# A change to a kernel

A Trainium2 kernel in raw Bass. Each change is traced through the code before it is run; then its result is given, and at the end why.

## The inputs

From the reference program:

~~~python
D_MODEL = 2048
BATCH = 1
SEQ = 256
DEPTH = 1
N_HEADS = 16
Q_LORA_RANK = 512
KV_LORA_RANK = 512
QK_NOPE_DIM = 128
QK_ROPE_DIM = 64
V_HEAD_DIM = 128
ROPE_THETA = 10000.0
ATTN_WIDTH = N_HEADS * V_HEAD_DIM
Q_BLOCK = 128
POOL_WIDTH = D_MODEL // 2
POOL_WINDOWS = (2, 4, 8, 16)
POOL_GROUPS = len(POOL_WINDOWS)
POOL_GROUP_DIM = POOL_WIDTH // POOL_GROUPS
N_MEM = 256
MEM_HEADS = 4
MEM_HEAD_DIM = D_MODEL // MEM_HEADS
D_FF = 5632
CONV_WIDTH = 3
EPS = 1e-6
IN_SIZES = (Q_LORA_RANK, KV_LORA_RANK, QK_ROPE_DIM, POOL_WIDTH, D_MODEL, D_MODEL)
D_IN = Q_LORA_RANK + KV_LORA_RANK + QK_ROPE_DIM + POOL_WIDTH + 2 * D_MODEL
kernel_name = "hybrid_mla_pool_memxattn_convffn"
_drawn_inputs = setup_inputs
def setup_inputs(seed: int = 0) -> dict:
    key = jax.random.key(seed)
    ks = iter(jax.random.split(key, 40))
    L = DEPTH
    def w(shape, fan_in):
        return jax.random.normal(next(ks), shape, jnp.float32) * fan_in ** -0.5
    def gain(shape):
        return 1.0 + 0.05 * jax.random.normal(next(ks), shape, jnp.float32)
    x = jax.random.normal(next(ks), (BATCH, SEQ, D_MODEL), jnp.float32)
    mem = jax.random.normal(next(ks), (BATCH, N_MEM, D_MODEL), jnp.float32)
    offset = jax.random.randint(next(ks), (BATCH, 1), 0, 4096, jnp.int32)
    positions = (offset + jnp.arange(SEQ, dtype=jnp.int32)[None, :]).astype(jnp.int32)
    return {
        "x": x,
        "mem": mem,
        "positions": positions,
        "g_mix_pre": gain((L, D_MODEL)),
        "w_in": w((L, D_MODEL, D_IN), D_MODEL),
        "g_q_a": gain((L, Q_LORA_RANK)),
        "w_q_b": w((L, Q_LORA_RANK, N_HEADS * (QK_NOPE_DIM + QK_ROPE_DIM)), Q_LORA_RANK),
        "g_kv_a": gain((L, KV_LORA_RANK)),
        "w_kv_b": w((L, KV_LORA_RANK, N_HEADS * (QK_NOPE_DIM + V_HEAD_DIM)), KV_LORA_RANK),
        "w_attn_br": w((L, ATTN_WIDTH, D_MODEL), ATTN_WIDTH),
        "w_pool_grp": w((L, POOL_GROUPS, POOL_GROUP_DIM, POOL_GROUP_DIM), POOL_GROUP_DIM),
        "pool_scale": gain((L, POOL_WIDTH)),
        "w_pool_br": w((L, POOL_WIDTH, D_MODEL), POOL_WIDTH),
        "w_mix_out": w((L, D_MODEL, D_MODEL), D_MODEL),
        "g_mix_post": gain((L, D_MODEL)),
        "g_mem_pre": gain((L, D_MODEL)),
        "g_mem_kv": gain((L, D_MODEL)),
        "w_mem_q": w((L, D_MODEL, D_MODEL), D_MODEL),
        "w_mem_kv": w((L, D_MODEL, 2 * D_MODEL), D_MODEL),
        "w_mem_o": w((L, D_MODEL, D_MODEL), D_MODEL),
        "g_mem_post": gain((L, D_MODEL)),
        "g_ffn_pre": gain((L, D_MODEL)),
        "w_ffn_in": w((L, D_MODEL, 2 * D_FF), D_MODEL),
        "conv_w": w((L, CONV_WIDTH, 2 * D_FF), CONV_WIDTH),
        "conv_b": 0.01 * jax.random.normal(next(ks), (L, 2 * D_FF), jnp.float32),
        "w_ffn_out": w((L, D_FF, D_MODEL), D_FF),
        "g_ffn_post": gain((L, D_MODEL)),
    }
def setup_inputs(seed=0):
    import zlib
    import numpy as np
    out = dict(_drawn_inputs(seed))
    spreads = {}
    factors = {'g_q_a': 7.245, 'g_kv_a': 4.976, 'conv_b': 7.934, 'pool_scale': 7.794}
    for name, (base, spread) in spreads.items():
        noise = np.random.default_rng([zlib.crc32(name.encode()), seed]).standard_normal(out[name].shape)
        drawn = base * np.exp(spread * noise) if base else spread * noise
        out[name] = __import__('jax').numpy.asarray(drawn.astype(out[name].dtype))
    for name, factor in factors.items():
        out[name] = (out[name] * factor).astype(out[name].dtype)
    return out
~~~

## The kernel

This version passes the check below. Parts that the changes do not touch are left out, as marked.

~~~python
from contextlib import ExitStack
import numpy as np
import concourse.bass as bass
from concourse import mybir
ALU = mybir.AluOpType
ACT = mybir.ActivationFunctionType
AX = mybir.AxisListType
F32 = mybir.dt.float32
F32R = mybir.dt.float32r
I32 = mybir.dt.int32
P = 128
NEG = -1.0e30
THETA = 10000.0
EPS = 1e-6
# ... lines 15 to 23 left out
def hybrid_layer(nc, a, out, x3_spill):
    S, D = a["x"].shape[1:]
    TT = S // P
# ... lines 27 to 35 left out
    KF = DFF // P
    NC = 512
    ND = D // NC
    NF = DFF // NC
# ... lines 40 to 59 left out
    V_FIN = V_MO + ND * 8
    V_FOUT = V_FIN + 2 * NF * 8
# ... lines 62 to 66 left out
    def pair_units(p, groups, kinds, ku=KF // 2):
        forms = iter([(p, g, f) for g in range(groups) for f in FORMS])
        plain = iter([(p, k, c) for c in range(2) for k in range(2 * groups, ku)])
# ... lines 70 to 85 left out
    FOUT = PAIR0 + PAIR1
    NU = len(FOUT)
    START = (0, len(PAIR0), NU)
# ... lines 89 to 97 left out
    U_FIN = U_MO + ND
    U_FOUT = U_FIN + 1
# ... lines 100 to 107 left out
    N_X, N_Q, N_C, N_MEM, N_Y1, N_X2, N_Y2, N_X3, N_Y3 = range(9)
# ... lines 109 to 129 left out
    def sem(name):
        return ctx.enter_context(nc.semaphore(name))
# ... lines 132 to 139 left out
    part = sb(ctx, "part", [P, 9, TT, 4])
    ssq = sb(ctx, "ssq", [P, 9, TT])
    var = sb(ctx, "var", [P, 9, TT])
    std = sb(ctx, "std", [P, 9, TT])
    rstd = sb(ctx, "rstd", [P, 9, TT])
# ... lines 145 to 202 left out
    memv, memv_words = sb_two(memp, "memv", [P, TT, D])
# ... lines 204 to 214 left out
    gT = sb(ffn, "gT", [P, 2, KF, S], F32R)
    rtok = sb(ffn, "rtok", [P, S])
    dump = sb(ffn, "dump", [P, NC])
# ... lines 218 to 223 left out
    y3 = sb(tail, "y3", [P, TT, D])
    last_in = ExitStack()
    x3 = sb(last_in, "x3", [P, TT, D])
# ... lines 227 to 234 left out
    sb(sums, "y3_stays", [P, TT, D])
# ... lines 236 to 244 left out
    gpost3 = asum[:, :, :, :].rearrange("p m j s -> p (m j s)")
# ... lines 246 to 253 left out
    psum = ctx.enter_context(nc.psum_tensor("bank", [P, 8, 512], F32))
    bank = [psum[:, i, :] for i in range(8)]
# ... lines 256 to 260 left out
    gate = (acc[0], sc[1])
    FIRST = ((0, 4), (2, 6))
    MQ_FIRST = ((2, 6), (0, 2), (6, 0), (2, 6))
    MOUT_FIRST = (6, 2, 0, 2)
    w_loaded = [sem(f"w_loaded{s}") for s in range(RAW_SLOTS)]
    w_first, w_third, x_first, hi_half, x_lo0 = (sem(n) for n in (
        "w_first", "w_third", "x_first", "hi_half", "x_lo0"))
    hi_done, lo_done, w_used = sem("hi_done"), sem("lo_done"), sem("w_used")
    acc0_ready = sem("acc0_ready")
    acc_out = [sem("acc0_out"), sem("acc1_out")]
    t_filled, t_hi, t_out = sem("t_filled"), sem("t_hi"), sem("t_out")
    at_filled, at_out = sem("at_filled"), sem("at_out")
# ... lines 273 to 278 stand in the diff
    rope_step, trig_ok, abs_ok, rope_ok, ang_ok = (sem(n) for n in (
        "rope_step", "trig_ok", "abs_ok", "rope_ok", "ang_ok"))
    z_ok, q_filled, q_copied_out, q_sum, k_filled, k_copied_out, k_sum = (sem(n) for n in (
        "z_ok", "q_filled", "q_copied_out", "q_sum", "k_filled", "k_copied_out", "k_sum"))
    s_filled, s_max, s_nmax, s_exp, s_rsum, s_norm = (sem(n) for n in (
        "s_filled", "s_max", "s_nmax", "s_exp", "s_rsum", "s_norm"))
    mp_ok, kpe_zero, kpe_copied = sem("mp_ok"), sem("kpe_zero"), sem("kpe_copied")
    mrg_mul, mrg_ok = sem("mrg_mul"), sem("mrg_ok")
    mem_ok, keys_filled, keys_copied, keys_sum = (sem(n) for n in (
        "mem_ok", "keys_filled", "keys_copied", "keys_sum"))
    mem_in, x_again, gpost_in = sem("mem_in"), sem("x_again"), sem("gpost_in")
    y_gained, res_done = sem("y_gained"), sem("res_done")
    m_filled, m_max, m_nmax, m_exp, m_rsum, m_norm = (sem(n) for n in (
        "m_filled", "m_max", "m_nmax", "m_exp", "m_rsum", "m_norm"))
    mpT_filled, mpT_hi, mpT_out = sem("mpT_filled"), sem("mpT_hi"), sem("mpT_out")
    mq_filled, mq_copied, mq_sum, mq_hi, mq_lo, mscale_ok = (sem(n) for n in (
        "mq_filled", "mq_copied", "mq_sum", "mq_hi", "mq_lo", "mscale_ok"))
    kv_hi, kv_lo = sem("kv_hi"), sem("kv_lo")
    spill, x3_in, stored = sem("spill"), sem("x3_in"), sem("stored")
    ga_filled, conv_step, gconv, uconv, gelu_ok, f_mul, f_hi, f_lo = (sem(n) for n in (
        "ga_filled", "conv_step", "gconv", "uconv", "gelu_ok", "f_mul", "f_hi", "f_lo"))
    half_out, sum_step, rdiag_ok, r_filled, r_out = (sem(n) for n in (
        "half_out", "sum_step", "rdiag_ok", "r_filled", "r_out"))
    b_loaded = [sem(f"b_loaded{h}") for h in range(2 * RAW_SLOTS)]
    mb_loaded = [sem(f"mb_loaded{h}") for h in range(2 * RAW_SLOTS)]
    mf_added, mxs_step, mxs_full, mxs_hi, mxs_lo, mix_copied, mix_step = (sem(n) for n in (
        "mf_added", "mxs_step", "mxs_full", "mxs_hi", "mxs_lo", "mix_copied", "mix_step"))
    vb_loaded = [sem(f"vb_loaded{h}") for h in range(2 * RAW_SLOTS)]
    vf_added, vxs_step, vxs_full, vxs_hi, vxs_lo, vq_copied, v_step = (sem(n) for n in (
        "vf_added", "vxs_step", "vxs_full", "vxs_hi", "vxs_lo", "vq_copied", "v_step"))
    f_added, xs_step, xs_full, xs_hi, xs_lo, q_copied, y_step = (sem(n) for n in (
        "f_added", "xs_step", "xs_full", "xs_hi", "xs_lo", "q_copied", "y_step"))
# ... lines 311 to 314 left out
    def normed(n, t=TT - 1):
        return n + 1 + (t if n in (N_Y2, N_Y3) else 0) + (1 if n > N_Y2 else 0)
# ... lines 317 to 327 left out
        both = whi[:, v % AHEAD, 0:8 * ROPE].rearrange("p (k n) -> p k n", n=2 * ROPE)
        src = raw[:, (v // 2) % RAW_SLOTS, v % 2, 0:4 * ROPE].rearrange("p (k n) -> p k n", n=ROPE)
        return both[:, :, 0:ROPE], both[:, :, ROPE:2 * ROPE], src
    SQ = {}
    count = 0
    for n, parts in ((N_X, 8), (N_Q, 2), (N_C, 2), (N_MEM, 8), (N_Y1, 8), (N_X2, 8), (N_Y2, 8), (N_X3, 8), (N_Y3, 8)):
        SQ[n] = count
# ... lines 335 to 337 left out
    B11, B21, B12, B22, Q1, Q6, Q5, Q7 = 0, 1, 4, 5, 2, 3, 6, 7
    FREED = {Q6: 1, Q7: 3, Q5: 4, B11: 5, B21: 6, B12: 7, B22: 8}
# ... lines 340 to 372 left out
    HOME, LANDED, FREE, BLOCKS, SUM_OF, _ = plan(FOUT, V_FOUT, 4)
# ... lines 374 to 393 left out
    def _(sp):
        def load(c, cs, src, n, kts=4):
            s = cs % RAW_SLOTS
            if not (isinstance(c, int) and c < RAW_SLOTS):
                sp.wait_ge(lo_done, 2 * c - 2 * RAW_SLOTS + 2)
# ... lines 399 to 446 left out
        def head_load(c, cs, src, n):
            s = cs % RAW_SLOTS
            sp.wait_ge(lo_done, 2 * c - 2 * RAW_SLOTS + 2)
# ... lines 450 to 470 left out
        def until(what, added):
            kind, n = what
            sp.wait_ge(lo_done if kind == "low" else added, n)
# ... lines 474 to 521 left out
        for i, q in enumerate((0, 2, 4, 6, 1, 3, 5, 7)):
            t, o = q % 2, slice(q // 2 * NC, (q // 2 + 1) * NC)
            sp.wait_ge(res_done, 16 + i + 1)
            sp.dma_start(outtok[:, t, o], y3[:, t, o]).then_inc(stored, 16)
        sp.wait_ge(stored, 16 * 8)
    @block.gpsimd
    def _(pool):
# ... lines 529 to 533 left out
        for j in range(HALF):
            last = pool.memset(invf[:, j:j + 1], float(freq[j]))
        last.then_inc(consts_ok, 1)
        pool.memset(kpe[:, :, :], 0.0).then_inc(kpe_zero, 1)
        for g, w in enumerate(WINDOWS):
            pool.memset(pm1[:, g, :], 1.0 / w)
            last = pool.memset(pm0[:, g, w - 1:S], 1.0 / w)
            for t in range(w - 1):
                last = pool.memset(pm0[:, g, t:t + 1], 1.0 / (t + 1))
        last.then_inc(pm_step, 1)
# ... lines 544 to 558 left out
        for b in (0, 2):
            last = pool.affine_select(out=mask[:, b * P:(b + 1) * P], in_=mask[:, b * P:(b + 1) * P],
                                      compare_op=ALU.is_ge, fill=NEG, base=0, pattern=[[-1, P]],
                                      channel_multiplier=1)
            last.then_inc(consts_ok, 1)
        with pool.Fori(0, ND) as i:
            for t in range(TT):
                pool.wait_ge(acc_out[t], U_ATT + 4 * i + 3)
# ... lines 567 to 579 left out
    def _(pe):
        def half(t, vs, lhs, kts, n, u, first, last, to=acc):
            s = vs % AHEAD
            if first and to[t] is acc[t] and not (isinstance(u, int) and u == 0):
                pe.wait_ge(acc_out[t], u)
            for kk, k in enumerate(kts):
                hi, lo = lhs(0, k)[:, t * P:(t + 1) * P], lhs(1, k)[:, t * P:(t + 1) * P]
                wh, wl = whi[:, s, kk * n:(kk + 1) * n], wlo[:, s, kk * n:(kk + 1) * n]
# ... lines 588 to 592 left out
        def unit(v, vs, lhs, kts, n, u, first, last, to=acc):
            pe.wait_ge(lo_done, v + 1)
            mm = half(0, vs, lhs, kts, n, u, first, last, to)
            if last:
                mm.then_inc(acc0_ready, 1)
            half(1, vs, lhs, kts, n, u, first, last, to).then_inc(w_used, 1)
# ... lines 599 to 638 left out
        def products(dst, t, v, lhs, kts, part_, weights, first=False, half_of=(0, 1)):
# ... lines 640 to 645 left out
        for kk in range(2):
# ... lines 647 to 655 left out
            pe.wait_ge((x_lo0, t_out)[kk], 1)
            for t in range(TT):
                products(acc[t], t, V_LAT, lhsA, (0, 1), 1, whi, False, (kk,))
        pe.wait_ge(lo_done, 1)
# ... lines 660 to 669 left out
        pe.wait_ge(lo_done, V_LAT + 2)
# ... lines 671 to 704 left out
        def kpe_unit(v):
            s = (V_KPE + v) % AHEAD
            pe.wait_ge(lo_done, V_KPE + v + 1)
            if v == 0:
                pe.wait_ge(acc_out[0], U_KPE)
# ... lines 710 to 715 left out
        def kpe_turn():
            pe.wait_ge(kpe_copied, 1)
            pe.wait_ge(acc_out[1], U_KPE)
            for t in range(TT):
                mm = pe.transpose(acc[1][:, t * P:(t + 1) * P], kpe_raw[:, t * P:(t + 1) * P], ident[:, :])
            mm.then_inc(acc0_ready, 1)
        for v in range(4):
            kpe_unit(v)
            if v == 0:
                for t in range(TT):
                    pe.wait_ge(acc_out[t], U_POOLIN + 2)
# ... lines 727 to 731 left out
        for g in range(4):
            pe.wait_ge(lo_done, V_GRP + g + 1)
# ... lines 734 to 737 left out
            for j in range(2):
                dst = four[g][:, j * S:(j + 1) * S]
                for c in range(2):
                    o = c * 2 * P + j * P
                    wh, wl = whi[:, s, o:o + P], wlo[:, s, o:o + P]
# ... lines 743 to 762 left out
        def heads_unit(v, vs, part_, k, first_filled):
            s = vs % AHEAD
            pe.wait_ge(lo_done, v + 1)
            for b in range(2):
                for kk in range(2):
                    for j in range(2):
# ... lines 769 to 771 left out
                        pe.matmul(to[:, :], whi[:, s, o:o + P], lat[:, :, kt, :], start=(k == 0 and kk == 0), stop=False)
                        mm = pe.matmul(to[:, 0:S], wlo[:, s, o:o + P], lat[:, 0, kt, :],
                                       start=False, stop=(k == 1 and kk == 1))
# ... lines 775 to 777 left out
        def pair_job(i, m, k):
# ... lines 779 to 803 left out
            if k == 4:
                pe.wait_ge(at_out, f + 3)
                t_wait(T_O + pair)
                for h in range(2):
                    vcol = slice((2 * m + h) * P, (2 * m + h + 1) * P)
# ... lines 809 to 856 left out
        ya_column(0, nothing)
        with pe.Fori(1, ND) as n:
            ya_column(n, merged(n - 1))
        for k in range(8):
            if k < 6 and k % 2 == 0:
                pe.wait_ge(t_out, T_MRG + k + 2)
            if k == 6:
                pe.wait_ge(t_out, T_MRG + 8)
            unit(V_MIX + k, k, lhsA, (2 * k, 2 * k + 1), NC, U_MIX, k == 0, k == 7)
            merged(ND - 1)(k)
        def mem_job(k):
            for f in ((), (), (0,), (1,), (2,), (3,), (4, 5), (6, 7))[k]:
# ... lines 869 to 885 stand in the diff
            dst = bank[{"w11": Q1, "w21": B11, "w22": B12, "f7": B21, "f4": Q5, "f6": Q6, "f5": Q7}[f]]
            for kk in range(2):
                if f == "w11":
                    hi, lo = (x[:, h, 4 * g + kk, 0:P] for h in range(2))
                elif f == "w21":
                    hi, lo = (x[:, h, 4 * g + 2 + kk, 0:P] for h in range(2))
                elif f == "f7":
                    hi, lo = (x[:, h, 4 * g + 2 + kk, P:S] for h in range(2))
                else:
                    hi, lo = (xs[{"f4": 0, "f6": 1, "f5": 2, "w22": 3}[f]][:, h, 2 * g + kk, :] for h in range(2))
                mm = split3(dst, hi, lo, v, kk, opens and kk == 0, closes and kk == 1)
            return mm
        def banks_of(u):
            p, g, f = u
            if f in (0, 1):
                return ((B11, B21), (B12, B22))[f]
            return ({"w11": Q1, "w21": B11, "w22": B12, "f7": B21, "f4": Q5, "f6": Q6, "f5": Q7}[f],)
        def mixed():
            begin = {b: min(n for n in range(NM) if b in banks_of(MIXED[n])) for b in range(8)}
            end = {b: max(n for n in range(NM) if b in banks_of(MIXED[n])) for b in range(8)}
            for n in range(NM):
                u, v = MIXED[n], V_MIXP + n
                pe.wait_ge(lo_done, v + 1)
                if u == (1, 0, "w22"):
                    pe.wait_ge(mxs_lo, 4)
                for b in banks_of(u):
                    if begin[b] == n and b in (B11, B21):
                        pe.wait_ge(acc_out[b], U_MIX + 2)
                    elif begin[b] == n and b in (B12, B22):
                        pe.wait_ge(sq_done, SQ[N_Y1] + 4)
# ... lines 916 to 920 left out
                else:
                    for t, b in enumerate(banks_of(u)):
                        mm = plain(u, v, actA, t, begin[b] == n, end[b] == n)
# ... lines 924 to 933 left out
        def keys_column(n, job):
            first = FIRST[1 - n % 2]
            for k in range(8):
                v = V_MKV + 8 * n + k
                pe.wait_ge(lo_done, v + 1)
                if n == 1 and k == 0:
                    pe.wait_ge(mix_step, 8)
                    pe.wait_ge(sq_done, SQ[N_X2])
# ... lines 942 to 944 left out
                for b in range(2):
# ... lines 946 to 950 left out
                    for kk in range(2):
                        for j in range(2):
                            o = kk * NC + (2 * b + j) * P
                            kt = 2 * k + kk
# ... lines 955 to 965 left out
        def values(p):
# ... lines 967 to 969 left out
            for n in span:
                u, v = VALUES[n], V_VAL + n
                pe.wait_ge(lo_done, v + 1)
                if u == (0, 0, "w22"):
                    pe.wait_ge(vxs_lo, 4)
                for b in banks_of(u):
                    if begin[b] == n and p == 0 and b in (B11, B21, B12, B22):
# ... lines 977 to 1025 left out
        def queries_column(n, job):
            for k in range(8):
                v = V_MQ + 8 * n + k
                pe.wait_ge(lo_done, v + 1)
# ... lines 1030 to 1077 left out
        for k in range(4, 8):
            pe.wait_ge(lo_done, last_v + k + 1)
            mm = half(0, last_v + k, lhs_o, (2 * k, 2 * k + 1), NC, last_u, False, k == 7)
        mm.then_inc(acc0_ready, 1)
# ... lines 1082 to 1085 left out
        def a_fill():
            for t in range(TT):
                pe.wait_ge(acc_out[t], U_FIN + 1)
# ... lines 1089 to 1099 left out
        def turned(v, vs, m, k):
            pe.wait_ge(lo_done, v + 1)
# ... lines 1102 to 1112 left out
        def ffn_turn(i, first):
            for k in range(4 if first else 0, 16):
                v, kts = V_FIN + k, (2 * k, 2 * k + 1)
                if first and k == 4:
# ... lines 1117 to 1121 left out
                    pe.wait_ge(lo_done, v + 1)
# ... lines 1123 to 1125 left out
                elif first and k == 6:
                    pe.wait_ge(t_hi, 2 * (T_X3 + 7) + 2)
                    pe.wait_ge(lo_done, v + 1)
# ... lines 1129 to 1149 left out
        for t in range(TT):
            for k in range(4):
# ... lines 1152 to 1158 left out
                elif (t, k) == (0, 3):
# ... lines 1160 to 1162 left out
                    pe.wait_ge(lo_done, v + 1)
                    mm = products(gate[0], 0, v, lhsA, kts, 0, wlo)
                else:
                    if k % 2 == 0:
                        pe.wait_ge(t_out, f + 1)
                    if t == 0:
                        pe.wait_ge(lo_done, v + 1)
# ... lines 1170 to 1181 left out
        def fout(p, to):
            span = range(START[p], START[p + 1])
            begin = {b: min(n for n in span if b in banks_of(FOUT[n])) for b in range(8)}
            end = {b: max(n for n in span if b in banks_of(FOUT[n])) for b in range(8)}
            for n in range(START[p], to):
                pe.wait_ge(lo_done, V_FOUT + n + 1)
                if FOUT[n] == (0, (KF - 4) // 2, 0):
                    pe.wait_ge(f_lo, 2 * NF)
                if FOUT[n] == (0, 0, "w11"):
                    pe.wait_ge(uconv, 2 * NF)
                if FOUT[n] == (0, 0, "w22"):
                    pe.wait_ge(xs_lo, 4)
                if FOUT[n] == (1, G0, "w22"):
                    pe.wait_ge(xs_lo, 8)
                for b in banks_of(FOUT[n]):
                    if p == 1 and begin[b] == n:
                        if b == Q1:
                            pe.wait_ge(q_copied, 1)
                        else:
                            pe.wait_ge(y_step, FREED[b])
                if FOUT[n][2] in FORMS:
                    b = banks_of(FOUT[n])[0]
                    formed(FOUT[n], V_FOUT + n, gT, XS, begin[b] == n, end[b] == n).then_inc(w_used, 1)
                else:
                    for t, b in enumerate(banks_of(FOUT[n])):
                        mm = plain(FOUT[n], V_FOUT + n, gT, t, begin[b] == n, end[b] == n)
                    mm.then_inc(w_used, 1)
# ... lines 1209 to 1221 stand in the diff
        def hi(v, vs):
            if isinstance(v, int) and v >= N_UNITS:
                return
            c = (vs // 2) % RAW_SLOTS
            turn = v // 8 if isinstance(v, int) else None
            if turn == 0 and v == 2:
                act.wait_ge(w_third, 16)
            else:
                act.wait_ge(w_loaded[c], CHUNK_IN * visits(v))
            if v >= AHEAD:
                act.wait_ge(w_used, v - AHEAD + 1)
            if isinstance(v, int) and V_KPE <= v < V_GRP:
# ... lines 1234 to 1238 left out
        def hi_at(base, i, per, k):
            ks = base + k + AHEAD
            c = (ks // 2) % RAW_SLOTS
            if isinstance(i, int):
                v = ks + per * i
                if v < N_UNITS:
                    hi(v, v)
# ... lines 1246 to 1250 left out
        def evac(u, v, dst, n=None, width=NC, func=ACT.Copy, src=acc):
            if n is not None:
                act.wait_ge(rstd_done, normed(n))
            for t in range(TT):
                if t == 0:
                    act.wait_ge(acc0_ready, u + 1)
                else:
                    act.wait_ge(w_used, v + 1)
                scale = 1.0 if n is None else rstd[:, n, t:t + 1]
                act.activation(dst[t], src[t][:, 0:width], func, scale=scale).then_inc(acc_out[t], 1)
        def square(n, k, src, dst=None, squares=sc[0][:, :]):
            j, t = k // 2, k % 2
            if SQ[n] + k > 0:
                act.wait_ge(sq_done, SQ[n] + k)
            act.activation(squares, src, ACT.Square,
                           accum_out=part[:, n, t, j:j + 1] if dst is None else dst).then_inc(sq_done, 1)
        def root(n):
            act.wait_ge(var_done, normed(n))
            act.activation(std[:, n, :], var[:, n, :], ACT.Sqrt).then_inc(std_done, 1)
        def square_of(n, t):
            act.wait_ge(sq_done, SQ[n] + 6 + t)
            act.activation(sc[0][:, :], acc[t][:, :], ACT.Square,
                           accum_out=part[:, n, t, ND - 1:ND]).then_inc(sq_done, 1)
        def root_of(n, t):
            act.wait_ge(var_done, normed(n, t))
            act.activation(std[:, n, t:t + 1], var[:, n, t:t + 1], ACT.Sqrt).then_inc(std_done, 1)
        def t_split(f, fs, dst, scale=None, ready=None, banks=tr, gains=gcol):
# ... lines 1278 to 1281 left out
            for j in range(2):
                act.activation(dst[j], banks[fs % len(banks)][:, j * S:(j + 1) * S], ACT.Copy,
                               scale=1.0 if scale is None else gains[:, scale + j:scale + j + 1]).then_inc(t_hi, 1)
        def at_copy(f, fs, dst, width=512, parts=P):
# ... lines 1286 to 1289 left out
        act.activation(warm[:, :], ident[:, 0:TT], ACT.Sqrt)
# ... lines 1291 to 1297 left out
        for j in range(2):
            act.activation(actA[:, 0, j, :], four[3 * j][:, 0:S], ACT.Copy,
                           scale=gmix[:, j:j + 1]).then_inc(t_hi, 1)
            if j == 0:
                act.wait_ge(w_first, 16)
            o = slice(j * NC, (j + 1) * NC)
            act.activation(whi[:, 0, o], raw[:, 0, 0, o], ACT.Copy).then_inc((hi_half, hi_done)[j], 1)
        for k in range(1, 4):
            x_split(k)
            hi(k, k)
        act.wait_ge(part_zero, 1)
        for k in range(16):
# ... lines 1310 to 1326 left out
            if k % 8 == 7:
                for t in range(TT):
                    act.wait_ge(acc_out[t], U_LAT + k // 8 + 1)
# ... lines 1330 to 1347 left out
        for k in range(8):
# ... lines 1349 to 1355 left out
            if k == 4:
                act.wait_ge(acc0_ready, U_KPE + 1)
                for t in range(TT):
                    act.activation(kpe_two[:, t, :], acc[1][:, t * P:(t + 1) * P], ACT.Copy,
                                   scale=rstd[:, N_X, t:t + 1]).then_inc(acc_out[t], 1)
# ... lines 1361 to 1379 left out
        def exponentials(pair, h):
            act.wait_ge(s_nmax, 2 * pair + h + 1)
            for t in range(TT):
                pr = prob[:, h, t * P:(2 * t + 1) * P]
                act.activation(pr, pr, ACT.Exp, bias=nmax[:, h, t:t + 1], scale=SCALE,
                               accum_out=ssum[:, h, t:t + 1]).then_inc(s_exp, 1)
# ... lines 1386 to 1428 left out
        def branch_out(u, n, v, dst, y):
            for t in range(TT):
                if t == 0:
                    act.wait_ge(acc0_ready, u + n + 1)
                else:
                    act.wait_ge(w_used, v + 1)
                act.activation(dst[t], acc[t][:, :], ACT.Copy).then_inc(acc_out[t], 1)
                act.wait_ge(acc_out[t], u + n + 1)
                act.wait_ge(sq_done, SQ[y] + 2 * n + t)
                act.activation(sc[0][:, :], dst[t], ACT.Square,
                               accum_out=part[:, y, t, bass.ds(n, 1)]).then_inc(sq_done, 1)
        def prewarm(n):
            act.activation(warm[:, :], var[:, n, :], ACT.Sqrt)
        def column(base, u, n, dst, norm, job, y=None, ahead=()):
# ... lines 1443 to 1477 left out
        def mem_split(k):
# ... lines 1479 to 1483 left out
            if k == 7:
                act.dma_start(gpost, a["g_mix_post"].broadcast_to([P, D])).then_inc(gpost_in, 16)
# ... lines 1486 to 1559 left out
        def mem_head(n):
            def job(k):
# ... lines 1562 to 1568 left out
                if k == 2:
                    act.wait_ge(mscale_ok, 2)
                    act.wait_ge(m_nmax, n + 1)
                    for t in range(TT):
                        act.activation(mp_sb[:, t, :], sc[0][:, t * S:(t + 1) * S], ACT.Exp, bias=mnmax[:, t:t + 1],
                                       scale=mscale[:, 0, t:t + 1], accum_out=msum[:, t:t + 1]).then_inc(m_exp, 1)
# ... lines 1575 to 1614 left out
        def last_head(k):
            if k == 5:
# ... lines 1617 to 1619 left out
                act.dma_start(gpost, a["g_mem_post"].broadcast_to([P, D])).then_inc(gpost_in, 16)
# ... lines 1621 to 1633 left out
        def x3_square(i):
            j, t = X3_ORDER[i]
            act.wait_ge(res_done, x3_at(j, t))
            act.wait_ge(sq_done, SQ[N_X3] + i)
            act.activation(sc[0][:, :], bufX[:, t, j * NC:(j + 1) * NC], ACT.Square,
                           accum_out=part[:, N_X3, t, j:j + 1]).then_inc(sq_done, 1)
# ... lines 1640 to 1642 left out
        act.wait_ge(acc0_ready, U_MO + ND)
# ... lines 1644 to 1662 left out
        def up_hi(i, b):
            act.wait_ge(f_mul, 2 * i + b + 1)
            act.activation(gT[:, 0, bass.ds(4 * i + 2 * b, 2), :], cu[:, 2 * b:2 * b + 2, :],
# ... lines 1666 to 1705 left out
        def f_hi_of(n):
            act.wait_ge(w_used, V_FOUT + n - AHEAD + 1)
            u, s = FOUT[n], (V_FOUT + n) % AHEAD
# ... lines 1709 to 1716 left out
        def y_square(j, t, ready):
            act.wait_ge(y_step, ready)
            act.wait_ge(sq_done, SQ[N_Y3] + 2 * j + t)
            act.activation(dump[:, :], y3[:, t, j * NC:(j + 1) * NC], ACT.Square,
                           accum_out=part[:, N_Y3, t, j:j + 1]).then_inc(sq_done, 1)
        def q_copy(p):
            act.wait_ge(w_used, V_FOUT + FORM_END[p] + 1)
            act.activation(y3[:, 0, 2 * p * NC:(2 * p + 1) * NC], bank[Q1], ACT.Copy).then_inc(q_copied, 1)
        for n in range(NU):
            if n == FORM_END[0] + 1:
                q_copy(0)
            if n + AHEAD < NU:
# ... lines 1729 to 1734 left out
            if n == START[1] - 1:
                y_square(0, 0, 5)
                y_square(0, 1, 6)
            if n - START[1] in (3, 4, 5, 6):
                i = n - START[1] - 3
                xs_split((0, 2, 1, 3)[i], 2 * G0, 2 * G1, 5 + i)
            if n == START[1] + 2:
                y_square(1, 0, 7)
                y_square(1, 1, 8)
            if n == FORM_END[1] + 1:
                act.wait_ge(w_used, V_FOUT + FORM_END[1] + 1)
                act.dma_start(gpost3, a["g_ffn_post"].broadcast_to([P, D])).then_inc(gpost_in, 16)
                act.dma_start(x3[:, :, :], x3_spill.rearrange("(t p) d -> p t d", p=P)).then_inc(x3_in, 16)
                q_copy(1)
            if n == FORM_END[1] + 4:
                y_square(2, 0, 8 + 5)
# ... lines 1751 to 1758 stand in the diff
            c, w = (vs // 2) % RAW_SLOTS, width(vs)
            dve.wait_ge(hi_done, v + 1)
            if isinstance(v, int) and V_KPE <= v < V_GRP:
                his, los, src = kpe_halves(v)
                dve.tensor_tensor(los, src, f32(his), ALU.subtract).then_inc(lo_done, 1)
                return
            dve.tensor_tensor(wlo[:, vs % AHEAD, 0:w], raw[:, c, vs % 2, 0:w], f32(whi[:, vs % AHEAD, 0:w]),
                              ALU.subtract).then_inc(lo_done, 1)
        def lo_at(base, i, per, k):
            v = base + k + AHEAD + i * per
            if isinstance(v, int) and v >= N_UNITS:
                return
            lo(v, base + k + AHEAD if not isinstance(v, int) else v)
        def t_split(f, fs, hi_, lo_, scale=None, banks=tr, gains=gcol):
            dve.wait_ge(t_hi, 2 * f + 2)
            for j in range(2):
                src = banks[fs % len(banks)][:, j * S:(j + 1) * S]
                if scale is None:
                    op = dve.tensor_tensor(lo_[j], src, f32(hi_[j]), ALU.subtract)
                else:
                    op = dve.scalar_tensor_tensor(out=lo_[j], in0=src, scalar=gains[:, scale + j:scale + j + 1],
                                                  in1=f32(hi_[j]), op0=ALU.mult, op1=ALU.subtract)
# ... lines 1781 to 1783 left out
        def sum_of_squares(n, parts, width=D):
            dve.wait_ge(sq_done, SQ[n] + parts)
            dve.tensor_reduce(ssq[:, n, :], part[:, n, :, :], AX.X, ALU.add).then_inc(sum_done, 1)
            dve.wait_ge(sum_done, normed(n))
            dve.tensor_scalar(var[:, n, :], ssq[:, n, :], 1.0 / width, EPS, ALU.mult, ALU.add).then_inc(var_done, 1)
        def norm(n, parts, width=D):
            sum_of_squares(n, parts, width)
            dve.wait_ge(std_done, normed(n))
            dve.reciprocal(rstd[:, n, :], std[:, n, :]).then_inc(rstd_done, 1)
        def latent_norm(n, j):
            dve.wait_ge(rstd_done, normed(n))
            for t in range(TT):
                dve.tensor_scalar(zlat[:, j, t, :], zlat[:, j, t, :], rstd[:, n, t:t + 1], None,
                                  ALU.mult).then_inc(z_ok, 1)
        def variance_of(n, t):
            o = slice(t, t + 1)
            dve.wait_ge(sq_done, SQ[n] + 6 + t + 1)
            dve.tensor_reduce(ssq[:, n, o], part[:, n, o, :], AX.X, ALU.add).then_inc(sum_done, 1)
            dve.wait_ge(sum_done, normed(n, t))
            dve.tensor_scalar(var[:, n, o], ssq[:, n, o], 1.0 / D, EPS, ALU.mult, ALU.add).then_inc(var_done, 1)
        def rstd_of(n, t):
            o = slice(t, t + 1)
            dve.wait_ge(std_done, normed(n, t))
            dve.reciprocal(rstd[:, n, o], std[:, n, o]).then_inc(rstd_done, 1)
            dve.wait_ge(rstd_done, normed(n, t))
        def last_gain(t, y, gain):
            o = slice((ND - 1) * NC, ND * NC)
            dve.tensor_tensor(y[:, t, o], acc[t][:, :], gain[:, o], ALU.mult).then_inc(acc_out[t], 1)
# ... lines 1812 to 1816 left out
        def rotate(xs, ys, first_step, rotations):
            if not isinstance(rotations, int):
                dve.wait_ge(rope_ok, rotations)
            for h, x in enumerate(xs):
                x1, x2 = x[:, :, 0:HALF], x[:, :, HALF:ROPE]
                y1, y2 = ys[h][:, :, 0:HALF], ys[h][:, :, HALF:ROPE]
                dve.tensor_tensor(y1, x1, cosT[:, :, :], ALU.mult)
                dve.tensor_tensor(rope_part(h, 0), x2, sinT[:, :, :], ALU.mult)
                dve.tensor_tensor(y2, x2, cosT[:, :, :], ALU.mult)
                last = dve.tensor_tensor(rope_part(h, 1), x1, sinT[:, :, :], ALU.mult)
            last.then_inc(rope_step, 1)
            dve.wait_ge(rope_step, first_step + 1)
            for h, y in enumerate(ys):
                y1, y2 = y[:, :, 0:HALF], y[:, :, HALF:ROPE]
                dve.tensor_tensor(y1, y1, rope_part(h, 0), ALU.subtract)
                last = dve.tensor_tensor(y2, y2, rope_part(h, 1), ALU.add)
            last.then_inc(rope_ok, 1)
        def rope_part(h, j):
            return ropet[:, j, h * TT * HALF:(h + 1) * TT * HALF].rearrange("p (t c) -> p t c", t=TT)
        dve.memset(part[:, :, :, :], 0.0).then_inc(part_zero, 1)
# ... lines 1837 to 1839 left out
        for j in range(2):
            dve.wait_ge(t_hi, j + 1)
            op = dve.scalar_tensor_tensor(out=actA[:, 1, j, :], in0=four[3 * j][:, 0:S],
                                          scalar=gmix[:, j:j + 1], in1=f32(actA[:, 0, j, :]),
                                          op0=ALU.mult, op1=ALU.subtract)
            op.then_inc((x_lo0, t_out)[j], 1)
        lo(0, 0)
        for k in range(1, 4):
            x_split(k)
            lo(k, k)
        for k in range(16):
# ... lines 1851 to 1854 left out
            if k == 5:
                dve.wait_ge(std_done, normed(N_X))
                dve.reciprocal(rstd[:, N_X, :], std[:, N_X, :]).then_inc(rstd_done, 1)
# ... lines 1858 to 1895 left out
        for t in range(TT):
            dve.wait_ge(acc_out[t], U_KPE + 1)
# ... lines 1898 to 1905 left out
        def row_max(n, h):
# ... lines 1907 to 1911 left out
            dve.tensor_reduce(smax[:, h, 0:1], prob[:, h, 0:P], AX.X, ALU.max).then_inc(s_max, 1)
            dve.wait_ge(s_max, 3 * n + 3)
            dve.tensor_scalar(nmax[:, h, :], smax[:, h, :], -SCALE, None, ALU.mult).then_inc(s_nmax, 1)
        def normalise(n, h):
# ... lines 1916 to 1918 left out
            for t in range(TT):
                o = slice(t * P, (2 * t + 1) * P)
                dve.tensor_scalar(prob[:, h, o], prob[:, h, o], rsum[:, h, t:t + 1], None,
                                  ALU.mult).then_inc(s_norm, 1)
# ... lines 1923 to 1931 left out
        with dve.Fori(0, NQ) as i:
            for k in range(24):
# ... lines 1934 to 1947 left out
                if k in (3, 4):
                    m, pair = k - 3, 2 * i + k - 3
                    if m == 0:
                        for t in range(TT):
                            dve.wait_ge(acc_out[t], U_ATT + 4 * i + 1)
# ... lines 1953 to 1965 left out
        def merge(n):
            def job(k):
                if k == 0:
                    for t in range(TT):
                        dve.wait_ge(acc_out[t], U_YA + n + 1)
                        dve.wait_ge(mp_ok, 2 * ND + 1)
                        y, g, b = (kch[:, t, :], bufX[:, t, bass.ds(n * NC, NC)], bufY[:, t, bass.ds(n * NC, NC)])
                        dve.tensor_tensor(y, y, g, ALU.mult).then_inc(mrg_mul, 1)
# ... lines 1974 to 2022 left out
        def mem_split(k):
            if k in (1, 2):
                mix_sums_lo(k + 1)
            if k == 0:
                norm(N_MEM, 8)
                dve.wait_ge(rstd_done, normed(N_MEM))
                dve.wait_ge(mem_in, 16)
            if k < 4:
                for t in range(TT):
                    o = memv[:, t, k * NC:(k + 1) * NC]
                    dve.tensor_scalar(o, o, rstd[:, N_MEM, t:t + 1], None, ALU.mult).then_inc(mem_ok, 1)
# ... lines 2034 to 2195 left out
        def mem_head(n):
            def job(k):
# ... lines 2198 to 2202 left out
                if k == 1:
# ... lines 2204 to 2207 left out
                    dve.tensor_tensor(mnmax[:, :], mmax[:, :], mscale[:, 1, :], ALU.mult).then_inc(m_nmax, 1)
                if k == 3:
# ... lines 2210 to 2212 left out
                    for t in range(TT):
                        dve.tensor_scalar(mp_sb[:, t, :], mp_sb[:, t, :], mrsum[:, t:t + 1], None,
                                          ALU.mult).then_inc(m_norm, 1)
# ... lines 2216 to 2246 left out
        dve.wait_ge(rstd_done, normed(N_X2))
        for h in range(2):
            dve.tensor_scalar(mscale[:, h, :], rstd[:, N_X2, :], (MSCALE, -MSCALE)[h], None, ALU.mult).then_inc(mscale_ok, 1)
# ... lines 2250 to 2262 left out
        def x3_residual(j, t):
# ... lines 2264 to 2267 left out
            dve.wait_ge(acc_out[t], U_MO + ND)
            dve.scalar_tensor_tensor(out=bufX[:, t, o], in0=bufY[:, t, o], scalar=rstd[:, N_Y2, t:t + 1],
                                     in1=bufX[:, t, o], op0=ALU.mult, op1=ALU.add).then_inc(res_done, 1)
# ... lines 2271 to 2304 left out
        def conv(src, dst, col, first_step, done):
            tile = [(src[j], dst[:, j, :],
                     [ccol[:, c, bass.ds(col + j, 1)] for c in range(4)]) for j in range(2)]
            for x, y, w in tile:
                dve.tensor_scalar(y, x, w[2], w[3], ALU.mult, ALU.add).then_inc(conv_step, 1)
            for j, (x, y, w) in enumerate(tile):
                dve.wait_ge(conv_step, first_step + j + 1)
                dve.scalar_tensor_tensor(out=y[:, 1:S], in0=x[:, 0:S - 1], scalar=w[1], in1=y[:, 1:S],
                                         op0=ALU.mult, op1=ALU.add).then_inc(conv_step, 1)
            for j, (x, y, w) in enumerate(tile):
                dve.wait_ge(conv_step, first_step + j + 3)
                last = dve.scalar_tensor_tensor(out=y[:, 2:S], in0=x[:, 0:S - 2], scalar=w[0], in1=y[:, 2:S],
                                                op0=ALU.mult, op1=ALU.add)
            last.then_inc(done, 1)
        def halves(i, m, b):
# ... lines 2320 to 2324 left out
            dve.tensor_tensor(a, a, rtok[:, :].unsqueeze(1).broadcast_to([P, 2, S]), ALU.mult).then_inc(sum_step, 1)
# ... lines 2326 to 2328 left out
        def up_conv(i, b):
# ... lines 2330 to 2333 left out
            dve.tensor_tensor(u, u, cg[:, 2 * b:2 * b + 2, :], ALU.mult).then_inc(f_mul, 1)
# ... lines 2335 to 2351 left out
        def r_diag():
            dve.wait_ge(rstd_done, normed(N_X3))
            dve.memset(ones, 1.0).then_inc(rdiag_ok, 1)
            for t in range(TT):
                last = dve.tensor_scalar(rdiag[:, t, :], ident[:, :], rstd[:, N_X3, t:t + 1], None, ALU.mult)
            last.then_inc(rdiag_ok, 1)
# ... lines 2358 to 2382 left out
        def f_lo_of(n):
            s = (V_FOUT + n) % AHEAD
            dve.wait_ge(hi_done, V_FOUT + n + 1)
            dve.tensor_tensor(wlo[:, s, :], form_at(FOUT[n]), f32(whi[:, s, :]),
                              ALU.subtract).then_inc(lo_done, 1)
        def f_add(n):
            p, g, f = FOUT[n]
# ... lines 2390 to 2401 left out
        def xs_make(i0, i1, n, batch):
            def x(h, a_, t):
                return f32(gT[:, h, 4 * i0:4 * i1, t * P:(t + 1) * P]).rearrange(
# ... lines 2405 to 2408 left out
            if n == 0:
                dve.wait_ge(w_used, V_FOUT)
# ... lines 2411 to 2437 left out
        def combine(p, n):
            ya, yb = (y3[:, t, 2 * p * NC:(2 * p + 1) * NC] for t in range(TT))
            yc, ye = (y3[:, t, (2 * p + 1) * NC:(2 * p + 2) * NC] for t in range(TT))
            if n == 1:
                dve.wait_ge(q_copied, p + 1)
                op = dve.tensor_tensor(ye, bank[Q6], ya, ALU.add)
            elif n == 2:
                dve.wait_ge(y_step, 8 * p + 1)
                op = dve.tensor_tensor(yc, bank[Q5], ye, ALU.subtract)
            elif n == 3:
                op = dve.tensor_tensor(yb, bank[Q7], ye, ALU.add)
            elif n == 4:
                dve.wait_ge(y_step, 8 * p + 3)
                op = dve.tensor_tensor(ye, bank[Q5], yb, ALU.subtract)
            elif n == 5:
                dve.wait_ge(w_used, V_FOUT + max(LEFT_END[p], FORM_END[p]) + 1)
                op = dve.tensor_tensor(ya, bank[B11], ya, ALU.add)
# ... lines 2455 to 2470 stand in the diff
        for n in range(NU):
# ... lines 2472 to 2477 stand in the diff
                f_add(n + SUM_LEAD)
            if n < 8:
                up_job(NF - 1, n)
            elif n < 15:
                xs_make(0, G0, n - 8, 0)
            if n in (12, 13, 15, 16):
                xs_make(0, G0, 7 + (12, 13, 15, 16).index(n), 0)
            if n == START[1]:
                combine(0, 7)
                combine(0, 8)
                xs_make(G0, G1, 0, 1)
                xs_make(G0, G1, 1, 1)
            if START[1] < n <= START[1] + 5:
# ... lines 2491 to 2496 stand in the diff
        dve.wait_ge(gpost_in, 16 * 3)
# ... lines 2498 to 2517 stand in the diff
    ctx.close()
_INS = ["x", "mem", "positions", "g_mix_pre", "w_in", "g_q_a", "w_q_b", "g_kv_a", "w_kv_b", "w_attn_br",
        "w_pool_grp", "pool_scale", "w_pool_br", "w_mix_out", "g_mix_post", "g_mem_pre", "g_mem_kv", "w_mem_q",
        "w_mem_kv", "w_mem_o", "g_mem_post", "g_ffn_pre", "w_ffn_in", "conv_w", "conv_b", "w_ffn_out", "g_ffn_post"]
def kernel(**inputs):
    import concourse.bacc as _bacc
    from concourse.bass_utils import run_bass_kernel_spmd as _run
    nc = _bacc.Bacc("TRN2", target_bir_lowering=False, num_devices=1)
    arrays, aps = {}, {}
    for name in _INS:
        v = np.ascontiguousarray(inputs[name])
        arrays[f"in_{name}"] = v
# ... lines 2530 to 2536 left out
~~~

## The check

Each version is built for the chip and then run in the instruction-level simulator with its race detector on. The run must end, and the outputs must be finite and agree with the reference within bounds. A version can fail by a data race, a semaphore race, a deadlock, NaN or inf, wrong values, a read of memory that it has not written, or a refusal by the build. The simulator fills memory that was never written with NaN and refuses most reads of bytes that still belong to an earlier tile.

## Change 1, to the kernel above

~~~diff
--- before.py
+++ after.py
@@ -273,6 +273,7 @@
     x_in = [sem(f"x_in{q}") for q in range(ND)]
     gm_in, g_in, c_in, pos_in = sem("gm_in"), sem("g_in"), sem("c_in"), sem("pos_in")
     ident_ok, consts_ok, pm_ok, pm_step = sem("ident_ok"), sem("consts_ok"), sem("pm_ok"), sem("pm_step")
+    left_rests, left_seeded = sem("left_rests"), sem("left_seeded")
     part_zero = sem("part_zero")
     sq_done, sum_done, var_done, std_done, rstd_done = (sem(n) for n in (
         "sq_done", "sum_done", "var_done", "std_done", "rstd_done"))
@@ -869,17 +870,17 @@
                 pe.wait_ge(mem_ok, 2 * (f // 2) + 2)
                 t_fill(T_MEM + f, f, memv_words, 2 * f, four)
         column(V_MIX + 8, U_MIX + 1, lhsA, mem_job)
-        def split3(dst, hi, lo, v, kk, first, last):
+        def split3(dst, hi, lo, v, kk, first, last, seeded=False):
             wh, wl = whi[:, v % AHEAD, kk * NC:(kk + 1) * NC], wlo[:, v % AHEAD, kk * NC:(kk + 1) * NC]
-            pe.matmul(dst, hi, wh, start=first, stop=False)
-            pe.matmul(dst, hi, wl, start=False, stop=False)
-            return pe.matmul(dst, lo, wh, start=False, stop=last)
-        def plain(u, v, x, t, opens, closes):
+            pe.matmul(dst, hi, wh, start=first, stop=False, skip_group_check=seeded)
+            pe.matmul(dst, hi, wl, start=False, stop=False, skip_group_check=seeded)
+            return pe.matmul(dst, lo, wh, start=False, stop=last, skip_group_check=seeded)
+        def plain(u, v, x, t, opens, closes, seeded=False):
             p, kp, c = u
             dst = bank[((B11, B12), (B21, B22))[t][c]]
             for kk in range(2):
                 hi, lo = (x[:, h, 2 * kp + kk, t * P:(t + 1) * P] for h in range(2))
-                mm = split3(dst, hi, lo, v, kk, opens and kk == 0, closes and kk == 1)
+                mm = split3(dst, hi, lo, v, kk, opens and kk == 0, closes and kk == 1, seeded)
             return mm
         def formed(u, v, x, xs, opens, closes):
             p, g, f = u
@@ -1209,13 +1210,23 @@
         pe.wait_ge(f_lo, 2 * NF - 2)
         pe.wait_ge(gconv, 2 * NF)
         fout(0, START[1])
-        fout(1, NU - 4)
+        fout(1, NU - 6)
+        n = NU - 6
+        pe.wait_ge(lo_done, V_FOUT + n + 1)
+        plain(FOUT[n], V_FOUT + n, gT, 0, False, True).then_inc(left_rests, 1)
+        plain(FOUT[n], V_FOUT + n, gT, 1, False, False).then_inc(w_used, 1)
+        n = NU - 5
+        pe.wait_ge(lo_done, V_FOUT + n + 1)
+        plain(FOUT[n], V_FOUT + n, gT, 1, False, True)
+        pe.wait_ge(left_seeded, 1)
+        plain(FOUT[n], V_FOUT + n, gT, 0, False, False, seeded=True).then_inc(w_used, 1)
         for n in range(NU - 4, NU):
             pe.wait_ge(lo_done, V_FOUT + n + 1)
-            mm = plain(FOUT[n], V_FOUT + n, gT, 0, False, n == NU - 1)
+            mm = plain(FOUT[n], V_FOUT + n, gT, 0, False, n == NU - 1, seeded=True)
         mm.then_inc(acc0_ready, 1)
+        pe.wait_ge(left_seeded, 2)
         for n in range(NU - 4, NU):
-            mm = plain(FOUT[n], V_FOUT + n, gT, 1, False, n == NU - 1)
+            mm = plain(FOUT[n], V_FOUT + n, gT, 1, False, n == NU - 1, seeded=True)
         mm.then_inc(w_used, 4)
     @block.scalar
     def _(act):
@@ -1751,8 +1762,17 @@
                 y_square(2, 1, 8 + 6)
         prewarm(N_X3)
         for t in range(TT):
-            y_square(ND - 1, t, 8 + 7 + t)
-            root_of(N_Y3, t)
+            if t == 0:
+                act.wait_ge(acc0_ready, U_FOUT + 1)
+            else:
+                act.wait_ge(w_used, V_FOUT + NU)
+            act.wait_ge(sq_done, SQ[N_Y3] + 6 + t)
+            act.activation(dump[:, :], bank[(B12, B22)[t]], ACT.Square,
+                           accum_out=part[:, N_Y3, t, ND - 1:ND]).then_inc(sq_done, 1)
+            act.wait_ge(var_done, normed(N_Y3, t))
+            act.wait_ge(sq_done, SQ[N_Y3] + 7 + t)
+            act.activation(std[:, N_Y3, t:t + 1], part[:, N_Y3, t, ND - 1:ND], ACT.Sqrt,
+                           bias=var[:, N_Y3, t:t + 1], scale=1.0 / D).then_inc(std_done, 1)
     @block.vector
     def _(dve):
         def lo(v, vs):
@@ -2455,16 +2475,26 @@
             elif n == 6:
                 op = dve.tensor_tensor(yb, bank[B21], yb, ALU.add)
             elif n == 7:
-                if p == 0:
-                    dve.wait_ge(w_used, V_FOUT + START[1])
-                else:
-                    dve.wait_ge(acc0_ready, U_FOUT + 1)
+                dve.wait_ge(w_used, V_FOUT + START[1])
                 op = dve.tensor_tensor(yc, bank[B12], yc, ALU.add)
             else:
-                dve.wait_ge(w_used, V_FOUT + START[p + 1])
                 dve.wait_ge(y_step, 8 * p + 4)
                 op = dve.tensor_tensor(ye, bank[B22], ye, ALU.add)
             op.then_inc(y_step, 1)
+        def seed(t):
+            dve.wait_ge(y_step, 8 + 4)
+            if t == 0:
+                dve.wait_ge(left_rests, 1)
+            else:
+                dve.wait_ge(w_used, V_FOUT + NU - 4)
+            b = bank[(B12, B22)[t]]
+            dve.tensor_tensor(b, b, y3[:, t, 3 * NC:4 * NC], ALU.add).then_inc(left_seeded, 1)
+        def left_variance(t):
+            o = slice(t, t + 1)
+            dve.wait_ge(sq_done, SQ[N_Y3] + 6)
+            dve.tensor_reduce(ssq[:, N_Y3, o], part[:, N_Y3, o, 0:ND - 1], AX.X, ALU.add).then_inc(sum_done, 1)
+            dve.wait_ge(sum_done, normed(N_Y3, t))
+            dve.tensor_scalar(var[:, N_Y3, o], ssq[:, N_Y3, o], 1.0 / D, EPS, ALU.mult, ALU.add).then_inc(var_done, 1)
         for n in range(4, SUM_LEAD):
             if FOUT[n][2] in SUMS:
                 f_add(n)
@@ -2472,6 +2502,8 @@
             if n in (FORM_END[0] + 1, FORM_END[0] + 2):
                 for i in range(3):
                     combine(0, 3 * (n - FORM_END[0] - 1) + i + 1)
+            if n == NU - 6:
+                seed(0)
             if n + AHEAD < NU:
                 f_lo_of(n + AHEAD)
             if n + SUM_LEAD < NU and FOUT[n + SUM_LEAD][2] in SUMS:
@@ -2491,6 +2523,10 @@
                 xs_make(G0, G1, n - START[1] + 1, 1)
             if START[1] + 3 < n <= START[1] + 7:
                 xs_make(G0, G1, n - START[1] + 3, 1)
+            if n == NU - 4:
+                seed(1)
+                for t in range(TT):
+                    left_variance(t)
             if n in (FORM_END[1] + 1, FORM_END[1] + 2):
                 for i in range(3):
                     combine(1, 3 * (n - FORM_END[1] - 1) + i + 1)
@@ -2498,20 +2534,21 @@
         dve.wait_ge(x3_in, 16)
         def out_gain(t):
             o = slice((ND - 1) * NC, ND * NC)
-            dve.wait_ge(y_step, 8 + 7 + t)
-            dve.tensor_tensor(bank[(B12, B22)[t]], y3[:, t, o], gpost3[:, o], ALU.mult).then_inc(acc_out[t], 1)
+            if t == 0:
+                dve.wait_ge(acc0_ready, U_FOUT + 1)
+            else:
+                dve.wait_ge(w_used, V_FOUT + NU)
+            dve.tensor_tensor(y3[:, t, o], bank[(B12, B22)[t]], gpost3[:, o], ALU.mult).then_inc(acc_out[t], 1)
         def out_residual(j, t):
             if j < ND - 1:
                 residual(N_Y3, 2 * j + t, y3, x3, y3, 14)
                 return
             o = slice(j * NC, (j + 1) * NC)
             dve.wait_ge(acc_out[t], U_FOUT + 1)
-            dve.scalar_tensor_tensor(out=y3[:, t, o], in0=bank[(B12, B22)[t]], scalar=rstd[:, N_Y3, t:t + 1],
+            dve.scalar_tensor_tensor(out=y3[:, t, o], in0=y3[:, t, o], scalar=rstd[:, N_Y3, t:t + 1],
                                      in1=x3[:, t, o], op0=ALU.mult, op1=ALU.add).then_inc(res_done, 1)
         for t in range(TT):
-            combine(1, 7 + t)
             out_gain(t)
-            variance_of(N_Y3, t)
             rstd_of(N_Y3, t)
             for j in range(ND):
                 out_residual(j, t)
~~~

### Trace

1. Hunks in order.
- Semaphores `left_rests`, `left_seeded` added.
- `split3` and `plain` gain `seeded`, passed as `skip_group_check`.
- PE tail: `fout(1, NU - 6)`, units NU-6 and NU-5 by hand, then the last four units on B12 (bank 4) and B22 (bank 5), with waits on `left_seeded`.
- ACT tail: squares read B12/B22 directly; `Sqrt` takes `part[..., 3]` with bias `var` and scale 1/D.
- `combine`: cases 7 and 8 now serve only p = 0.
- New DVE helpers `seed`, `left_variance`.
- DVE loop: `seed(0)` at n = NU-6; `seed(1)` and both `left_variance` at n = NU-4.
- DVE tail: `out_gain` reads the bank and writes y3; the last residual reads y3; `combine(1, 7 + t)` and `variance_of` go.

2. PE counts. `w_used` is V_FOUT+NU-6 after `fout`. Unit NU-6 puts it at NU-5 (plus V_FOUT), unit NU-5 at NU-4, and the closing `mm.then_inc(w_used, 4)` at NU. The total is unchanged. `acc0_ready` still gets one increment. The old tail closed only one bank per half over its last four units, so those have c = 1. Whether NU-6 and NU-5 also have c = 1 depends on the left-out part of `pair_units`; no printed line contradicts it.

3. Does accumulation continue over the seed? B12 was opened by an earlier pair-1 unit with start; none of the last six has `opens` true. The Trainium skill's PSUM page says VectorE writes neither set nor clear the written bits, and that a matmul without the first flag adds where the bit is set. A nonzero seed is unsafe only where the bit is clear. Earlier matmuls cover all 512 columns and 128 partitions, so the bits are set and B12 + yc is kept. `stop=True` on unit NU-6 (t=0) and NU-5 (t=1) precedes each VectorE read, and later matmuls carry `skip_group_check`.

4. Are seeds ordered against PE? `seed(0)` waits `left_rests` 1, attached to the last t=0 matmul of NU-6. Meanwhile PE writes B22 for NU-6 and NU-5, another bank. PE waits `left_seeded` 1 before touching B12 again. `seed(1)` waits `w_used` V_FOUT+NU-4, attached after the B22 matmuls of NU-5; PE matmuls complete in program order. PE then works on B12 only, and waits `left_seeded` 2 before B22. Both directions are ordered. The operand mix is one PSUM fp32 input, one SBUF fp32 input and fp32 PSUM output, which VectorE may do.

5. Seed data: `combine(1, 2)` finishes yc at y_step 10, `combine(1, 4)` finishes ye at 12. `dve.wait_ge(y_step, 8 + 4)` covers both. Combines 5 and 6 touch ya and yb only.

6. Can DVE wait on itself? `seed(0)` heads iteration NU-6, and `combine(1, 4)` runs at FORM_END[1]+2 late in its iteration. So FORM_END[1]+2 must be at most NU-7. `left_variance` at NU-4 likewise needs `y_square(2, 1)`, which needs y_step 14. The order of PAIR1 is left out, so FORM_END[1] cannot be computed. The printed ACT line `n == FORM_END[1] + 4` shows only that FORM_END[1] is at most NU-5 if that block is to run. This remains open; nothing printed shows the bad case.

7. Remaining waits, granted step 6. At n = NU-6, low parts through NU-7+AHEAD are issued, so PE can reach NU-6. `f_hi_of(n)` waits `w_used` V_FOUT+n-AHEAD+1. The old tail holds four weight slots before one increment of four, so AHEAD is at least 4. With AHEAD = 4, the high part of NU-1 needs w_used NU-4, from unit NU-5, which needs `left_seeded` 1, given earlier by DVE at NU-6. Then `seed(1)` is met by the same w_used. `left_variance` needs SQ+6 from ACT's `y_square(2, 1)`, which needs y_step 14. PE's wait for `left_seeded` 2 comes after that seed. No cycle is found here.

8. Norm counts: `normed(8, 0)` = 8+1+0+1 = 10 and `normed(8, 1)` = 11; N_X3 ends at 9. `left_variance(0)` raises `sum_done` and `var_done` to 10, the second call to 11. ACT raises `std_done` to 10 and 11, and `rstd_of` waits for those. Each counter has one engine behind it.

9. Values: var = (sum of columns 0 to 2)/D + EPS; `Sqrt` computes part[3]/D + var. That equals the full mean plus EPS. `part[..., 0:ND-1]` is disjoint from column 3, which ACT writes. ACT waits `sq_done` SQ+7+t before reading column 3, and `var_done` before the bias. `dump` is reused only after SQ+6+t. The bias is a [P,1] fp32 operand, which the ScalarE page allows.

10. ACT and DVE at the end: both wait `acc0_ready` U_FOUT+1, then ACT squares B12 while `out_gain(0)` multiplies from B12. The same holds for B22 after w_used NU. Neither waits for the other. The PSUM page says two engines reading one bank at once also collide on the chip, so this is a real hazard of the hardware. Does it become a race in the check? Both are reads, so no order changes the values. The kernel also has `square_of` and `last_gain` as ACT and DVE readers of `acc[t]`, but the call order of the second is left out, so that does not settle it. As a data race between accesses, read against read has no writer. The Trainium skill does not say whether the simulator reports it; it stays a residual risk.

11. Overwrites in y3: `out_gain` writes column 3 after `seed(t)` read it. The path seed → `left_seeded` → PE → `acc0_ready`/`w_used` → DVE orders them. ACT no longer reads column 3 of y3. The last residual waits `acc_out[t]` U_FOUT+1, which is raised once per t as before. Columns 0 to 2 are rewritten by `residual` after DVE's wait for SQ+6, so ACT's squares of them are finished.

12. Removed waits: y_step now ends at 14. The printed waits on 15 and 16 (`y_square(ND - 1, ...)`, `out_gain`) are gone. `combine(0, 8)` loses its own w_used wait, but `combine(0, 7)` runs just before it on the same queue with the same value, V_FOUT+START[1]; PE's begin waits on `FREED` 7 and 8 are still met. What the argument 14 of `residual` is compared with is left out; the call is unchanged.

13. Weighing: the seeding is ordered both ways, the bits support it, the variance algebra is exact and every visible count agrees. Open points are the place of FORM_END[1] (a deadlock if too late) and the simultaneous reads of B12/B22 (a bank conflict if reported). The riskiest new access is the in-place seed of B12, closed by `left_rests` and `pe.wait_ge(left_seeded, 1)`. The forecast is a pass, with moderate confidence.

Verdict before the run: it passes the check (chance of passing: 66 in 100).

### Result

The version failed with a data race.

~~~text
PsumBankConflict: PSUM bank conflict (core 0): Activation READ(bank) and the earlier DVE READ(bank) both use PSUM bank 4, partitions 0-31, and nothing orders them: the earlier instruction is DVE instruction #1716 and engine Activation is only synchronized with DVE instructions through #1710.
Prior Instruction I-11996 : DVE TensorTensor wait:S[acc0_ready]>=37 out=[dt.float32@y3_set+1536:[[4096, 128], [1, 512]]] in=[dt.float32@bank_set+2048:[[4096, 128], [1, 512]], dt.float32@asum_set+1536:[[2048, 128], [1, 512]]] op=AluOpType.mult  update:S[acc0_out]++1
Current Instruction I-9562 : ACT Activation wait:S[sq_done]>=58 out=[dt.float32@dump_set:[[512, 128], [1, 512]], dt.float32@part_set+67:[[72, 128], [1, 1]]] in=[dt.float32@bank_set+2048:[[4096, 128], [1, 512]], 0, 1, 0] func=ActivationFunctionType.Square  update:S[sq_done]++1
~~~

## Trying a fix

Step 10 found this fault: after `acc0_ready` 37, DVE's `out_gain(0)` and ACT's `Square` (waiting `sq_done` 58) both read PSUM bank 4, B12, unordered. B22 has the same slip. Making `out_gain` wait for ACT's square supplies the missing order for both banks.

~~~diff
--- before.py
+++ after.py
@@ -2539,4 +2539,5 @@
             else:
                 dve.wait_ge(w_used, V_FOUT + NU)
+            dve.wait_ge(sq_done, SQ[N_Y3] + 7 + t)
             dve.tensor_tensor(y3[:, t, o], bank[(B12, B22)[t]], gpost3[:, o], ALU.mult).then_inc(acc_out[t], 1)
         def out_residual(j, t):
~~~

`SQ[N_Y3]` is 52, so DVE waits for 59 before reading B12 and 60 before B22, exactly the completions of ACT's two bank squares. ACT needs only `left_variance`, already issued, so no cycle arises, and its own waits order the later `sq_done` increments. The remaining risk is a fault hidden behind the first, chiefly in the left-out `residual` or in the seeded sums. A pass is likely. Chance of passing: 88 in 100.

The patched version passed the check.

The run confirms that the ordered reads of B12 and B22 pass; it was not run on a chip. The patch cures the fault and keeps the change, giving up the overlap of VectorE's multiply with ScalarE's `Square` of the same bank. The forecast's "ACT needs only `left_variance`" is false: the `Square` also waits on PE, through `acc0_ready` or `w_used`; `left_variance` feeds the `Sqrt`. VectorE issues both `seed` calls, which PE needs, before `out_gain(0)`, so the conclusion that no cycle arises still holds.

## Why change 1 failed

The deciding rule is on the Trainium skill's PSUM page: two engines on one bank and quadrant at once raise `PSUM_COLLISION`, reads against reads included. The fault is real on a chip when the two reads overlap: that page measured ScalarE and VectorE reads together as raising the error, with colliding readers mostly getting wrong data. Before the change `y_square` read y3, so ScalarE did not touch these two banks at the end.

The trace in hindsight. Step 10 found the very pair, then let it go: "Both are reads, so no order changes the values". It assumed that a race needs a writer. The PSUM page it cited says that colliding readers mostly get wrong data, so the values can change, and the result counts a PSUM bank conflict as a data race. Two waits on one PE increment, with no semaphore from one reader to the other, were enough to forecast a failure.

The deadlock that step 6 left open over FORM_END[1] did not occur: the simulated program reached `out_gain(0)`, and the patched version keeps that placement and passes. Step 13 ranked the seed as the riskiest access, although the tail reads were the ones without a closing line.

To carry over. When a change makes ScalarE and VectorE both read a PSUM bank after the same producer's semaphore, look for a wait that orders one reader after the other, directly or through other engines. Unordered accesses of one bank and quadrant by two engines are a conflict, two reads included.
